# Attention staging buffers rebalanced: one rotary slot fewer, one query slot more, with query loads issued a unit earlier and the projection pairs reordered

A Trainium2 kernel in Tile, reviewed for correctness before it was run.

## The reference

~~~python
import jax, jax.numpy as jnp
from jax import lax
import numpy as np
D_MODEL = 2048
BATCH = 1
SEQ = 512
DEPTH = 1
DEC_BATCH = 1
DEC_SEQ = 256
PAST_LEN = 128
MIX_WIDTH = D_MODEL
F_WIDTH = MIX_WIDTH // 2
F_GROUPS = 8
F_CH = F_WIDTH // F_GROUPS
A_WIDTH = MIX_WIDTH - F_WIDTH
HEAD_DIM = 64
N_Q_HEADS = A_WIDTH // HEAD_DIM
N_KV_HEADS = 4
GQA_GROUP = N_Q_HEADS // N_KV_HEADS
KV_WIDTH = N_KV_HEADS * HEAD_DIM
IN_WIDTH = F_WIDTH + A_WIDTH + 2 * KV_WIDTH
WINDOW = 128
BLOCK = 128
ROPE_THETA = 10000.0
D_FF = 4 * D_MODEL
EPS = 1e-6
NEG_INF = -1e30
kernel_name = "hymba_fnet_swa_encoder"
def rmsnorm(x, g):
    xf = x.astype(jnp.float32)
    y = xf * lax.rsqrt(jnp.mean(xf * xf, axis=-1, keepdims=True) + EPS)
    return (y * g.astype(jnp.float32)).astype(x.dtype)
def rope_tables(seq_len):
    inv_freq = 1.0 / (ROPE_THETA ** (jnp.arange(0, HEAD_DIM, 2, dtype=jnp.float32) / HEAD_DIM))
    pos = jnp.arange(seq_len, dtype=jnp.float32)
    ang = pos[:, None] * inv_freq[None, :]
    ang = jnp.concatenate([ang, ang], axis=-1)
    return jnp.cos(ang), jnp.sin(ang)
def apply_rope(x, cos, sin):
    half = HEAD_DIM // 2
    x1, x2 = x[..., :half], x[..., half:]
    rot = jnp.concatenate([-x2, x1], axis=-1)
    c = cos[None, :, None, :].astype(x.dtype)
    s = sin[None, :, None, :].astype(x.dtype)
    return x * c + rot * s
def fourier_mix(zf, w_f):
    spec = jnp.fft.fft2(zf.astype(jnp.float32), axes=(1, 3), norm='ortho')
    re = spec.real.astype(zf.dtype)
    return jnp.einsum('bsgc,gcd->bsgd', re, w_f)
def window_attention(q, k, v, sink):
    B, S = q.shape[0], q.shape[1]
    nb = S // BLOCK
    qb = q.reshape(B, nb, BLOCK, N_KV_HEADS, GQA_GROUP, HEAD_DIM)
    pad = ((0, 0), (BLOCK, BLOCK), (0, 0), (0, 0))
    kp = jnp.pad(k, pad).reshape(B, nb + 2, BLOCK, N_KV_HEADS, HEAD_DIM)
    vp = jnp.pad(v, pad).reshape(B, nb + 2, BLOCK, N_KV_HEADS, HEAD_DIM)
    kb = jnp.concatenate([kp[:, :-2], kp[:, 1:-1], kp[:, 2:]], axis=2)
    vb = jnp.concatenate([vp[:, :-2], vp[:, 1:-1], vp[:, 2:]], axis=2)
    scale = HEAD_DIM ** -0.5
    s = jnp.einsum('bnqhgd,bnkhd->bnhgqk', qb, kb).astype(jnp.float32) * scale
    blk = jnp.arange(nb)[:, None] * BLOCK
    qpos = blk + jnp.arange(BLOCK)[None, :]
    kpos = blk - BLOCK + jnp.arange(3 * BLOCK)[None, :]
    valid = (jnp.abs(qpos[:, :, None] - kpos[:, None, :]) <= WINDOW) \
        & (kpos >= 0)[:, None, :] & (kpos < S)[:, None, :]
    s = jnp.where(valid[None, :, None, None, :, :], s, NEG_INF)
    sink_l = sink.astype(jnp.float32).reshape(N_KV_HEADS, GQA_GROUP)[None, None, :, :, None, None]
    m = jnp.maximum(jnp.max(s, axis=-1, keepdims=True), sink_l)
    p = jnp.exp(s - m)
    p = p / (jnp.sum(p, axis=-1, keepdims=True) + jnp.exp(sink_l - m))
    o = jnp.einsum('bnhgqk,bnkhd->bnqhgd', p.astype(v.dtype), vb)
    return o.reshape(B, S, N_Q_HEADS, HEAD_DIM)
def hybrid_layer(x, ln_mix_g, w_in, w_fourier, attn_sink, out_norm_fourier_g,
                 out_norm_attn_g, w_out, ln_mlp_g, w_up, w_down):
    B, S, _ = x.shape
    h = rmsnorm(x, ln_mix_g)
    z = h @ w_in
    o1 = F_WIDTH
    o2 = o1 + A_WIDTH
    o3 = o2 + KV_WIDTH
    zf = z[..., :o1].reshape(B, S, F_GROUPS, F_CH)
    q = z[..., o1:o2].reshape(B, S, N_Q_HEADS, HEAD_DIM)
    k = z[..., o2:o3].reshape(B, S, N_KV_HEADS, HEAD_DIM)
    v = z[..., o3:].reshape(B, S, N_KV_HEADS, HEAD_DIM)
    of = fourier_mix(zf, w_fourier).reshape(B, S, F_WIDTH)
    cos, sin = rope_tables(S)
    q = apply_rope(q, cos, sin)
    k = apply_rope(k, cos, sin)
    oa = window_attention(q, k, v, attn_sink).reshape(B, S, A_WIDTH)
    mixed = jnp.concatenate([rmsnorm(of, out_norm_fourier_g), rmsnorm(oa, out_norm_attn_g)], axis=-1)
    x = x + mixed @ w_out
    h = rmsnorm(x, ln_mlp_g)
    u = jax.nn.relu(h @ w_up)
    x = x + (u * u) @ w_down
    return x
def setup_inputs(seed: int = 0) -> dict:
    key = jax.random.key(seed)
    ks = jax.random.split(key, 16)
    f32 = jnp.float32
    nrm = lambda k, shape, s: jax.random.normal(k, shape, f32) * s
    return {
        'x_prompt': nrm(ks[0], (BATCH, SEQ, D_MODEL), 1.0),
        'x_sample': nrm(ks[1], (DEC_BATCH, DEC_SEQ, D_MODEL), 1.0),
        'ln_mix_g': 1.0 + nrm(ks[2], (DEPTH, D_MODEL), 0.02),
        'w_in': nrm(ks[3], (DEPTH, D_MODEL, IN_WIDTH), D_MODEL ** -0.5),
        'w_fourier': nrm(ks[4], (DEPTH, F_GROUPS, F_CH, F_CH), F_CH ** -0.5),
        'attn_sink': nrm(ks[5], (DEPTH, N_Q_HEADS), 0.5),
        'out_norm_fourier_g': 1.0 + nrm(ks[6], (DEPTH, F_WIDTH), 0.02),
        'out_norm_attn_g': 1.0 + nrm(ks[7], (DEPTH, A_WIDTH), 0.02),
        'w_out': nrm(ks[8], (DEPTH, MIX_WIDTH, D_MODEL), MIX_WIDTH ** -0.5),
        'ln_mlp_g': 1.0 + nrm(ks[9], (DEPTH, D_MODEL), 0.02),
        'w_up': nrm(ks[10], (DEPTH, D_MODEL, D_FF), D_MODEL ** -0.5),
        'w_down': nrm(ks[11], (DEPTH, D_FF, D_MODEL), D_FF ** -0.5),
        'ln_final_g': 1.0 + nrm(ks[12], (D_MODEL,), 0.02),
    }
def trunk(x, ln_mix_g, w_in, w_fourier, attn_sink, out_norm_fourier_g,
          out_norm_attn_g, w_out, ln_mlp_g, w_up, w_down, ln_final_g):
    for l in range(DEPTH):
        x = hybrid_layer(x, ln_mix_g[l], w_in[l], w_fourier[l], attn_sink[l],
                         out_norm_fourier_g[l], out_norm_attn_g[l], w_out[l],
                         ln_mlp_g[l], w_up[l], w_down[l])
    return rmsnorm(x, ln_final_g)
def reference(x_prompt, x_sample, ln_mix_g, w_in, w_fourier, attn_sink,
              out_norm_fourier_g, out_norm_attn_g, w_out, ln_mlp_g, w_up,
              w_down, ln_final_g):
    y_prompt = trunk(x_prompt, ln_mix_g, w_in, w_fourier, attn_sink, out_norm_fourier_g,
                     out_norm_attn_g, w_out, ln_mlp_g, w_up, w_down, ln_final_g)
    y_sample = trunk(x_sample, ln_mix_g, w_in, w_fourier, attn_sink, out_norm_fourier_g,
                     out_norm_attn_g, w_out, ln_mlp_g, w_up, w_down, ln_final_g)
    return (y_prompt, y_sample)
_drawn_inputs = setup_inputs
def setup_inputs(seed=0):
    import zlib
    import numpy as np
    out = dict(_drawn_inputs(seed))
    spreads = {}
    factors = {'attn_sink': 8.0,
     'out_norm_fourier_g': 5.141,
     'out_norm_attn_g': 5.351,
     'ln_mlp_g': 3.671,
     'ln_final_g': 2.914}
    for name, (base, spread) in spreads.items():
        noise = np.random.default_rng([zlib.crc32(name.encode()), seed]).standard_normal(out[name].shape)
        drawn = base * np.exp(spread * noise) if base else spread * noise
        out[name] = __import__('jax').numpy.asarray(drawn.astype(out[name].dtype))
    for name, factor in factors.items():
        out[name] = (out[name] * factor).astype(out[name].dtype)
    return out
~~~

## The kernel before

This version passed the check below.

Parts that the change does not touch are left out, as marked.

~~~python
import heapq
import math
from contextlib import ExitStack
import numpy as np
import concourse.bass as bass
import concourse.tile as tile
from concourse import mybir
from concourse._compat import with_exitstack
F32 = mybir.dt.float32
F32R = mybir.dt.float32r
BF16 = mybir.dt.bfloat16
AF = mybir.ActivationFunctionType
ALU = mybir.AluOpType
AX = mybir.AxisListType
PSUM = bass.MemoryType.PSUM
DRAM = bass.MemoryType.DRAM
P = 128
D = 2048
SEQ = 512
DSEQ = 256
T = SEQ + DSEQ
NM = T // P
NK = D // P
DFF = 8192
NFF = DFF // P
FG = 8
NH = 16
NKV = 4
HD = 64
IN_W = 2560
EPS = 1e-6
HALF = T // 2
NEG = -1e30
@with_exitstack
def hybrid_encoder(ctx: ExitStack, tc: tile.TileContext, a: dict):
# ... lines 36 to 39 left out
    cpool = ctx.enter_context(tc.tile_pool(name="cpool", bufs=1))
    wpool = ctx.enter_context(tc.tile_pool(name="wpool", bufs=1))
    dpool = ctx.enter_context(tc.tile_pool(name="dpool", bufs=1, space=DRAM))
    ident = cpool.tile([P, P], F32, tag="ident", name="ident")
    ones = cpool.tile([P, P], F32, tag="ones", name="ones")
    nc.vector.memset(ones[:], 1.0)
    mhalf = cpool.tile([P, 8], F32, tag="mhalf", name="mhalf")
    nc.vector.memset(mhalf[:], -0.5)
    def edge(pool):
        pool.tile([P, 56], F32, tag="edge", name="edge")
    def stat(name, w=NM):
        return cpool.tile([P, w], F32, tag=name, name=name)
# ... lines 52 to 60 left out
    def wload(src, na, nb, pool=wpool, bufs=2):
        raw = pool.tile([P, na, nb], F32, tag="raw", name="raw", bufs=bufs)
        nc.sync.dma_start(raw[:], src)
        return raw
    def wsplit(raw, g=None):
        hi = wpool.tile(raw.shape, F32R, tag="wh", name="wh", bufs=4)
        lo = wpool.tile(raw.shape, F32R, tag="wl", name="wl", bufs=4)
# ... lines 68 to 88 left out
    zf_d = [dpool.tile([P, T], F32, tag=f"zf{i}", name=f"zf{i}") for i in range(FG)]
    zs_d = [dpool.tile([2 * P, T], F32, tag=f"zs{i}", name=f"zs{i}") for i in range(2)]
    kr_d = dpool.tile([4 * P, T], F32, tag="k", name="k")
    qr_d = [[dpool.tile([2 * P, T], F32, tag=f"q{c}{i}", name=f"q{c}{i}") for c in "hl"] for i in range(NKV)]
    of_d = dpool.tile([FG * P, T], F32, tag="of", name="ofd")
    oa_d = [dpool.tile([NH * HD, P], F32, tag=f"oa{i}", name=f"oad{i}") for i in range(NM)]
    y1_d = [[dpool.tile([P, 512], F32, tag=f"y1_{m}_{n}", name=f"y1_{m}_{n}") for n in range(4)] for m in range(NM)]
    x1_d = [[dpool.tile([P, 512], F32, tag=f"x1_{m}_{n}", name=f"x1_{m}_{n}") for n in range(4)] for m in range(NM)]
    w1_d = {x: [[dpool.tile([P, 4, 256], F32, tag=f"{x}{g}{e}", name=f"{x}{g}{e}") for e in range(2)] for g in range(2)] for x in ("s1", "s2")}
    b11_d = [dpool.tile([P, 8, HALF], F32, tag=f"b11{o}", name=f"b11{o}") for o in "hl"]
    s_d = [[dpool.tile([P, 2, HALF], F32, tag=f"s{i}_{j}", name=f"sd{i}_{j}") for j in range(NFF // 4)] for i in range(7)]
    gall = cpool.tile([P, 3 * NK], F32, tag="gall", name="gall")
# ... lines 101 to 106 left out
    def scale_rows(tmp_pool, ps, g, bufs=None):
        tmp = tmp_pool.tile([P, 4, P], F32, tag="tmp", name="tmp", bufs=bufs)
# ... lines 109 to 117 left out
    def out_load(i):
# ... lines 119 to 121 left out
        if 4 <= i < 20 and j >= 2:
            raws[i] = ap_.tile([P, FG, P], F32, tag="ofr", name="raw", bufs=2)[:].rearrange("p (a b) t -> p a (b t)", a=2)
# ... lines 124 to 126 left out
    def out_split(i, more=True):
# ... lines 128 to 130 left out
        if i >= 4:
            i += 4 if i + 4 < 20 or i < 18 else 2 if i >= 20 else len(out_seq)
        else:
            i += 2 if more else len(out_seq)
        if i < len(out_seq):
            out_load(i)
    of_raw = {}
    def load_of(m, tiles=None):
        of_raw[m] = tiles or [
            op.tile([P, FG, P], F32, tag=f"of{'hl'[m - 1]}-1", name="ofr")
            if m < 3 else ap_.tile([P, FG, P], F32, tag="ofr", name="ofr", bufs=2)
# ... lines 142 to 147 left out
    vp = vctx.enter_context(tc.tile_pool(name="vp", bufs=1, side="right", reuse_waits="tile"))
    vhl = vp.tile([P, NM, NKV, 2, HD], F32R, tag="vhl", name="vhl")
    edge(vp)
    kctx = ExitStack()
    with ExitStack() as ph:
        hp = ph.enter_context(tc.tile_pool(name="hp", bufs=1, reuse_waits="tile"))
        pp = ph.enter_context(tc.tile_pool(name="pp1", bufs=4, space=PSUM))
        xr = [[hp.tile([P, 8, HALF], F32, tag=f"xr{k}{t}", name=f"xr{k}{t}") for t in range(2)] for k in range(2)]
        xs = [hp.tile([P, 2, 8, HALF], F32R, tag=f"xs{i}", name=f"xs{i}") for i in range(2)]
        rb = hp.tile([P, T], F32, tag="rb", name="rb")
# ... lines 158 to 160 left out
        take7 = {"a11": (0, 0, 0), "s1": (1, 1, 0), "s2": (0, 1, 0), "s3": (1, 1, 1), "a22": (1, 0, 2), "s4": (0, 1, 1), "a12": (0, 0, 1)}
        NP7 = 4 * len(names7)
        raw7, w7, ps7, c7, put7 = {}, {}, {}, {}, []
        def load7(n):
# ... lines 165 to 168 left out
            for i, x in enumerate(terms7.get(s, (s,))[:2]):
                if n < 2 or i > 0:
                    raw = wpool.tile([P, 4, 256], F32, tag="raw", name="raw", bufs=2)
                else:
                    raw = hq["p"].tile([P, 4, 256], F32, tag="wr", name="wr", bufs=5)
# ... lines 174 to 189 left out
        def high7(n):
# ... lines 191 to 193 left out
            wh = wpool.tile([P, 4, 256], F32R, tag="wh", name="wh", bufs=4)
            nc.scalar.activation(wh[:], x[:], AF.Copy)
            w7[n] = wh
        def low7(n):
# ... lines 198 to 200 left out
            wl = wpool.tile([P, 4, 256], F32R, tag="wl", name="wl", bufs=4)
            nc.vector.tensor_tensor(out=wl[:], in0=x[:], in1=f32(wh[:]), op=ALU.subtract)
            w7[n] = (wh, wl)
        def product7(n):
# ... lines 205 to 208 left out
            if e == 0 and opens:
                for r in range(2):
                    ps7[bank, g, r] = pp.tile([P, 512], F32, **(dict(tag="f", bufs=4) if bank == "Y" and 2 * g + r < 4 else dict(tag="ps", bufs=4)), name="p7")
# ... lines 212 to 220 left out
        def out7(n):
# ... lines 222 to 227 left out
            for r in range(2):
# ... lines 229 to 232 left out
                else:
                    z = hq["p"].tile([P, HALF], F32, tag=f"z{c}{t}", name="z7", bufs=2 if how else 4)
# ... lines 235 to 251 left out
        def place(x, k, t):
            fx[x] = hp.tile([P, 8, HALF], F32R, tag=f"xr{k}{t}", name=f"xf{k}{t}")[:]
        def difference(e):
            fx["d"] = hq["p"].tile([P, 4, HALF], F32, tag="d7", name="d7")[:]
# ... lines 256 to 289 left out
        with tc.tile_pool(name="xp", bufs=2, reuse_waits="tile") as xp:
            wv = [xp.tile([P, 4, 256], F32, tag="raw", name="raw", bufs=4) for _ in range(4)]
            places = xs[1][:].rearrange("p o k t -> p (o k t)").rearrange("p (r o i t) -> p r o i t", r=6, o=2, i=4)
            places = [places[:, i] for i in range(6)]
            places += [xp.tile([P, 2, 4, P], F32R, tag="vt", name="vt", bufs=2)[:] for _ in range(2)]
            xhl = {}
            def load_x(m):
                xt = xp.tile([P, D], F32, tag="xt", name=f"xt{m}", bufs=3)
                if m < 2:
                    for q in range(4):
                        qs = slice(q * 512, (q + 1) * 512)
                        nc.sync.dma_start(xt[:, qs], x_rows(m)[:, qs])
                else:
                    nc.sync.dma_start(xt[:], x_rows(m))
# ... lines 304 to 307 left out
            def v_proj(m, between=None):
                pv = pp.tile([P, 512], F32, tag="f", bufs=4, name="pv")
                high = [(0, 0, j) for j in range(4)]
                low = [(1, 0, j) for j in range(4)], [(0, 1, j) for j in range(4)]
                if between is not None:
                    seq = [x for pair in zip(high, low[0]) for x in pair] + low[1]
                else:
                    seq = [x for three in zip(high, low[1], low[0]) for x in three]
# ... lines 316 to 325 left out
            def row_scale(m):
                dg = xp.tile([P, P], F32, tag="dg", name="dg", bufs=1)
# ... lines 328 to 330 left out
                pb = pp.tile([P, 512], F32, tag="f", bufs=4, name="pb")
# ... lines 332 to 335 left out
            gt = xp.tile([2 * 32, P], F32, tag="gt", name="gt", bufs=1)
# ... lines 337 to 341 left out
            def gains(r, n, c0):
                pg = pp.tile([P, 512], F32, tag="f", bufs=4, name="pg")
# ... lines 344 to 353 left out
            def four(m):
                pts = [pp.tile([P, 512], F32, tag="ps", bufs=4, name="pt") for _ in range(4)]
# ... lines 356 to 385 left out
            def idle(n):
                pw = pp.tile([P, 512], F32, tag="f", bufs=4, name="pw")
# ... lines 388 to 429 left out
        with tc.tile_pool(name="hq", bufs=1, reuse_waits="tile") as hq["p"], tc.manual_schedule(
# ... lines 431 to 450 left out
        fp = fctx.enter_context(tc.tile_pool(name="fp", bufs=1, reuse_waits="tile"))
        cc = fp.tile([P, 2, P], F32, tag="cc", name="cc")
        ssf = fp.tile([P, T], F32, tag="ssf", name="ssf")
        fst = {}
        def load_group(g):
            wf = fp.tile([P, P], F32, tag="wf", name="wf", bufs=2)
            nc.sync.dma_start(wf[:], a["w_fourier"][g])
            z = fp.tile([P, T], F32, tag="zf", name="zf", bufs=2)
# ... lines 459 to 462 left out
        tabh = fp.tile([P, 4, 256], F32R, tag="tabh", name="tabh")
        tabl = fp.tile([P, 4, 256], F32R, tag="tabl", name="tabl")
        for i in range(2):
            tab = fp.tile([P, 2, 256], F32, tag="zf", name="tab", bufs=2)
            nc.sync.dma_start(tab[:], a["c_pos"][:, 2 * i : 2 * i + 2, :])
            split(tabh[:, 2 * i : 2 * i + 2, :], tabl[:, 2 * i : 2 * i + 2, :], tab[:])
        def fold(g):
            z, wf = fst.pop(g)
            nc.vector.tensor_tensor(out=z[:], in0=z[:], in1=rb[:], op=ALU.mult)
            pc = pp.tile([P, 512], F32, tag="f", bufs=4, name="pc")
            cw = fp.tile([P, 2, 2, P], F32R, tag="cw", name="cw", bufs=2)
# ... lines 474 to 476 left out
            e = fp.tile([P, 320], F32, tag="fe", name="fe")
            o = fp.tile([P, 256], F32, tag="fo", name="fo")
            s = fp.tile([P, 6, P], F32, tag="fs", name="fs")
# ... lines 480 to 494 left out
            sh = fp.tile([P, 6, P], F32R, tag="sh", name="sh")
            sl = fp.tile([P, 6, P], F32R, tag="sl", name="sl")
            split(sh[:], sl[:], s[:])
            ah = fp.tile([P, 6, P], F32R, tag="ah", name="ah")
            al = fp.tile([P, 6, P], F32R, tag="al", name="al")
            fst[g] = (sh, sl, cw, ah, al)
        def stage1(g, b):
            sh, sl, cw, ah, al = fst[g]
            pa = pp.tile([P, 512], F32, tag="f", bufs=4, name="pa")
            if b == 0:
# ... lines 505 to 508 left out
                t = fp.tile([P, 2, P], F32, tag="ft", name="ft")
# ... lines 510 to 528 left out
        def stage2(g):
            ah, al = fst.pop(g)[3:]
            pe = pp.tile([P, 512], F32, tag="f", bufs=4, name="pe")
            pz = pp.tile([P, 512], F32, tag="f", bufs=4, name="pz2")
# ... lines 533 to 536 left out
            of = fp.tile([P, T], F32, tag="of", name="of")
# ... lines 538 to 543 left out
            else:
                sq = fp.tile([P, T], F32, tag="zf", name="sq", bufs=2)
# ... lines 546 to 549 left out
        def fourier_norm():
            ps_r = pp.tile([P, 512], F32, tag="f", bufs=4, name="ps_r")
            for m in range(NM):
                nc.tensor.matmul(ps_r[:, m : m + 1], ssf[:, m * P : (m + 1) * P], ones[:, 0:1], start=True, stop=True)
            rsqrt_of(r1[:], ps_r[:, :NM], FG * P, NM)
            fctx.close()
            zo["p"] = ph.enter_context(tc.tile_pool(name="zo", bufs=1, reuse_waits="tile"))
        zo = {}
        kt = {}
        def open_attention():
            kp = kt["kp"] = kctx.enter_context(tc.tile_pool(name="kp", bufs=1, side="right", reuse_waits="tile"))
            for name, shape, src in (
                ("mask", [P, 384], a["c_mask"]), ("cosr", [P, T], a["c_cos"]), ("sinr", [P, T], a["c_sin"]),
                ("sink", [P, 64], a["attn_sink"].partition_broadcast(P)),
            ):
                kt[name] = kp.tile(shape, F32, tag=name, name=name)
                nc.sync.dma_start(kt[name][:, : src.shape[1]], src)
            for t in (kt["cosr"][:], kt["sinr"][:]):
                nc.vector.tensor_tensor(out=t, in0=t, in1=rb[:], op=ALU.mult)
            kt["kd"] = kp.tile([P, NKV, T], F32R, tag="kd", name="kd")
        zt = {}
        t_zl, t_zp = 1.1, 1.9
        def z_tile(pair):
            zt[pair] = zo["p"].tile([P, 2, T], F32, tag="zs", name="zs") if pair in (2, 3) else kt["kp"].tile([P, 2, T], F32, tag="zs", name="zs", bufs=2)
        def load_z(pair):
            z_tile(pair)
            nc.sync.dma_start(zt[pair][:], zs_d[pair][:].rearrange("(b p) t -> p b t", p=P))
        ys = {}
        def cross(pair, s):
            ts = slice(s * 256, (s + 1) * 256)
            y = ys[pair, s] = kt["kp"].tile([P, 2, 256], F32, tag="zy", name="zy", bufs=2)
            for b in range(2):
                nc.gpsimd.tensor_tensor(out=y[:, b], in0=zt[pair][:, 1 - b, ts], in1=kt["sinr"][:, ts], op=ALU.mult)
        def turned(pair, s):
            ts = slice(s * 256, (s + 1) * 256)
            z, y = zt[pair][:, :, ts], ys.pop((pair, s))
            cb = kt["cosr"][:, ts].rearrange("p (o t) -> p o t", o=1).to_broadcast([P, 2, 256])
            nc.vector.tensor_tensor(out=z, in0=z, in1=cb, op=ALU.mult)
            for b, op in enumerate((ALU.subtract, ALU.add)):
                nc.vector.tensor_tensor(out=z[:, b], in0=z[:, b], in1=y[:, b], op=op)
        def parts(pair, s, when=lambda dt, fn: fn()):
            ts = slice(s * 256, (s + 1) * 256)
            z = zt[pair][:, :, ts]
            out, scale = ([kr_d[o * 2 * P : (o + 1) * 2 * P] for o in range(2)], None) if pair == 0 else (qr_d[order[pair]], HD ** -0.5)
            if pair == len(cols) - 1:
                hi = kt["kp"].tile([P, 2, 256], F32R, tag="zy", name="zh", bufs=2)
            else:
                hi = kt["kp"].tile([P, 2, 4, P], F32R, tag="qs", name="zh", bufs=2)[:, 0].rearrange("p (b h) t -> p b (h t)", b=2)
            put = lambda o, x: nc.scalar.dma_start(out[o][:, ts].rearrange("(b p) t -> p b t", p=P), x)
            if scale is None:
                nc.scalar.activation(hi[:], z, AF.Copy)
                low = lambda: nc.vector.tensor_tensor(out=z.bitcast(F32R), in0=z, in1=f32(hi[:]), op=ALU.subtract)
            else:
                nc.scalar.activation(hi[:], z, AF.Copy, scale=scale)
                low = lambda: nc.vector.scalar_tensor_tensor(
                    out=z.bitcast(F32R), in0=z, scalar=scale, in1=f32(hi[:]), op0=ALU.mult, op1=ALU.subtract
                )
            put(0, f32(hi[:]))
            when(t_zl, low)
            when(t_zp, lambda: put(1, z))
        def load_k():
            nc.sync.dma_start(f32(kt["kd"][:]), kr_d[:].rearrange("(p h) t -> p h t", h=NKV))
        units = [(b, g) for b in range(NM) for g in range(NKV)]
        state = {}
        def load_q(u):
            b, g = units[u]
            t0 = slice(b * P, (b + 1) * P)
            qs = kt["kp"].tile([P, 2, 4, P], F32R, tag="qs", name="qs", bufs=2)
            state[u] = {"qs": qs}
            for i in range(2):
                for o in range(2):
                    nc.sync.dma_start(f32(qs[i * HD : (i + 1) * HD, o]), qr_d[g][o][:, t0].rearrange("(d h) t -> d h t", h=4))
        todo = {}
        def after(piece, fn):
            todo.setdefault(piece, []).append(fn)
        for g in range(FG):
            p0 = (0.5, 1.5, 2.5, 3.5, 4.5, 5.5, 6.5, 7.5)[g]
            if g > 0:
                after(p0 - 1, lambda g=g: load_group(g))
            after(p0, lambda g=g: fold(g))
            for b in range(3):
                after(p0 + 1 + (b == 2) * 0.5, lambda g=g, b=b: stage1(g, b))
            after(p0 + 2, lambda g=g: stage2(g))
        after(10, fourier_norm)
        after(10, open_attention)
        cols = [2048, 1536, 1024, 1280, 1792]
        order = [None, 2, 0, 1, 3]
        for pair, t, ahead in ((0, 10.5, 10), (2, 11.5, None), (1, 13.5, 11), (3, 15, None)):
            if ahead is not None:
                after(ahead, lambda pair=pair: load_z(pair))
            for s in range(3):
                after(t + s // 2 * 0.5, lambda pair=pair, s=s: cross(pair, s))
                after(t + 0.5 + s // 2 * 0.5, lambda pair=pair, s=s: (turned(pair, s), parts(pair, s)))
        after(15, load_k)
        for u in range(2):
            after(17.5 + 0.5 * u, lambda u=u: load_q(u))
        after(18, lambda: load_of(0, [kt["kp"].tile([P, 4, P], F32, tag="zy", name="ofr", bufs=2) for _ in range(2)]))
        n_in = 4 * len(cols)
        in_raw, in_w = {}, {}
        def piece_load(p):
            if p < n_in:
                j, c0 = p % 4, cols[p // 4]
                in_raw[p] = wload(w_in[:, 4 * j : 4 * j + 4, c0 : c0 + 256], 4, 256)
            elif p < n_in + 2:
                out_load(p - n_in)
        def piece_split(p):
            if p < n_in:
                raw = in_raw.pop(p)
                wh, wl = in_w[p] = [wpool.tile([P, 4, 256], F32R, tag=f"w{c}", name=f"w{c}", bufs=4) for c in "hl"]
                hi, lo = (w[:].rearrange("p i (d h) -> p i h d", h=4) for w in (wh, wl))
                split(hi, lo, raw[:].rearrange("p i (h d) -> p i h d", h=4))
                piece_load(p + 2)
            else:
                out_split(p - n_in, p - n_in < 2)
        with tc.manual_schedule(engines={mybir.EngineType.SP}):
# ... lines 665 to 669 left out
        for piece in range(n_in):
            pair, j = divmod(piece, 4)
            if piece == 19:
                last.enter_context(tc.manual_schedule(engines={mybir.EngineType.SP, mybir.EngineType.Activation, mybir.EngineType.DVE, mybir.EngineType.Pool}))
            if j == 0:
                ps = [[pp.tile([P, 512], F32, tag="ps", bufs=4, name="pz") for _ in range(2)] for _ in range(2)]
            piece_split(piece + 2)
            wh, wl = in_w.pop(piece)
            for c in range(2):
# ... lines 679 to 687 left out
                if j == 3:
                    if c == 0 and pair >= 2:
                        z_tile(pair)
                    if pair < 2:
                        zs = fp.tile([P, T], F32, tag="zs", name="zs", bufs=2)
                        put = [zs[:, :HALF], zs[:, HALF:]]
                    else:
                        put = [zt[pair][:, c, s * HALF : (s + 1) * HALF] for s in range(2)]
                    for s in range(2):
                        (nc.vector.tensor_copy if piece == n_in - 1 and c == 1 else nc.scalar.copy)(put[s], ps[c][s][:, :HALF])
                    if pair < 2:
                        nc.scalar.dma_start(zs_d[pair][c * P : (c + 1) * P, :], zs[:])
                    if piece == n_in - 1 and c == 0:
                        piece_split(piece + 3)
# ... lines 702 to 708 left out
    op = out_ctx.enter_context(tc.tile_pool(name="op", bufs=1, reuse_waits="tile"))
    att = ExitStack()
    ap_ = att.enter_context(tc.tile_pool(name="att", bufs=2, reuse_waits="tile"))
    pp3 = att.enter_context(tc.tile_pool(name="pp3", bufs=1, space=PSUM, reuse_waits="tile"))
    mask, sink, kd = (kt[c] for c in ("mask", "sink", "kd"))
    def key_blocks(b):
        lo, hi = (0, 3) if b < 4 else (4, 5)
        return max(lo, b - 1), min(hi, b + 1)
    def qk(u, heads):
        b, g = units[u]
        k0, k1 = key_blocks(b)
        nk = (k1 - k0 + 1) * P
        st = state[u]
        for h in heads:
            s = tiles.pop("s", None) or pp3.tile([P, 512], F32, tag="s", name="s", bufs=3)
            st[f"s{h}"] = s
            for o in range(2):
                nc.tensor.matmul(s[:, :nk], st["qs"][:, 1 - o, h, :], kd[:, g, k0 * P : k0 * P + nk], start=(o == 0), stop=(o == 1))
    def row_max(u, heads):
        b, g = units[u]
        k0, k1 = key_blocks(b)
        nk = (k1 - k0 + 1) * P
        off = (k0 - b + 1) * P
        st = state[u]
        if heads[0] == 0:
            for x, w in (("mx", 4), ("nm", 4), ("rs", 4), ("es", 4), ("p", 4 * 384)):
                st[x] = ap_.tile([P, w], F32, tag=x, name=x)
# ... lines 736 to 747 left out
    def exps(u, heads):
        b, g = units[u]
        k0, k1 = key_blocks(b)
        nk = (k1 - k0 + 1) * P
# ... lines 752 to 759 left out
    def normalize(u):
        k0, k1 = key_blocks(units[u][0])
        nk = (k1 - k0 + 1) * P
        st = state[u]
# ... lines 764 to 771 left out
    def trans(u, kb):
        st = state[u]
        k0, k1 = key_blocks(units[u][0])
        if k0 + kb > k1:
            return
        pt = tiles.pop("t", None) or pp3.tile([P, 512], F32, tag="t", name="t", bufs=3)
        for h in range(4):
            nc.tensor.transpose(pt[:, h * P : (h + 1) * P], st["p"][:, h, kb * P : (kb + 1) * P], ident[:])
        th = ap_.tile([P, 512], F32R, tag="th", name="th", bufs=4)
        tl = ap_.tile([P, 512], F32R, tag="tl", name="tl", bufs=4)
# ... lines 782 to 784 left out
    def pv(u, kb):
        b, g = units[u]
        k0, k1 = key_blocks(b)
        if k0 + kb > k1:
            return
        st = state[u]
        if kb == 0:
            st["o"] = pp3.tile([P, 512], F32, tag="t", name="o", bufs=3)
# ... lines 793 to 800 left out
        if last:
            os = ap_.tile([HD, 4 * P], F32, tag="os", name="os", bufs=2)
# ... lines 803 to 816 left out
    def oa_tiles(m):
        oa[m] = [
            op.tile([P, 8, P], F32R, tag=f"of{c}{m - 1}", name=f"oa{c}{m}") for c in "hl"
        ] + [op.tile([P, P], F32, tag=f"sr{m}", name="sr")]
    def load_oa(m, when=lambda dt, fn: fn(), spare=None):
        oa_tiles(m)
        oh, ol, sr = oa[m]
        if spare is None:
            raws = [op.tile([P, 4, P], F32, tag="oar", name="oar", bufs=2)[:] for _ in range(2)]
# ... lines 826 to 842 left out
    t_trans, d_trans, t_th, t_tl, t_pv, d_pv, t_ob, t_os, t_put = 9.2, 1.05, 1.2, 1.4, 16.2, 0, 0.5, -0.6, 2.2
    t_w, t_of, t_xc, t_y, t_oa, t_oa0, t_oa1, t_lq = 42.05, 7.45, -0.05, 2.7, 67, 4.2, 4.95, 1.5
    t_low = {2: 3.3}
    t_cross, t_turn, t_parts = (0, 0.1, 52), (3, 6, 56), (8.7, 9.8, 58.2)
    t_sq, t_red, t_w3, d_w, t_of1, t_of2, t_lof, t_la = 6.7, 7.9, 1.65, 2.15, 3, 6.5, 15.2, 1
    events, clock = [], [0.0, 0]
    def at(t, fn):
        clock[1] += 1
        heapq.heappush(events, (t, clock[1], fn))
    def later(dt, fn):
        at(clock[0] + dt, fn)
    def run_events(t):
        while events and events[0][0] <= t:
            clock[0], _, fn = heapq.heappop(events)
            fn()
    for u in range(len(units)):
        t = pace * u + t_first
        for h in range(4):
            dt = t_qk + d_qk * h
            at(t + dt, lambda u=u, h=h: qk(u, (h,)))
            at(t + dt + t_max, lambda u=u, h=h: row_max(u, (h,)))
            at(t + dt + t_exp, lambda u=u, h=h: exps(u, (h,)))
        at(t + t_norm, lambda u=u: normalize(u))
        if u + 2 < len(units):
            at(t + t_lq + 2 * (u == 1), lambda u=u: load_q(u + 2))
        for kb in range(3):
            at(t + t_trans + d_trans * kb, lambda u=u, kb=kb: trans(u, kb))
            at(t + t_pv + d_pv * kb, lambda u=u, kb=kb: pv(u, kb))
    for s in range(3):
        at(t_cross[s], lambda s=s: cross(len(cols) - 1, s))
        at(t_turn[s], lambda s=s: turned(len(cols) - 1, s))
        at(t_parts[s], lambda s=s: parts(len(cols) - 1, s, later))
    at(t_oa, lambda: load_oa(0, later))
    for m in range(1, NM - 1):
        at(8 * (18 + m) - t_la, lambda m=m: load_oa(m, later))
    def split_of(m):
        for i, raw in enumerate(of_raw[m]):
            w = raw.shape[1]
            hi, lo = (ofs[m][o][:, w * i : w * i + w, :] for o in range(2))
            nc.scalar.activation(hi, raw[:], AF.Copy)
            low = lambda hi=hi, lo=lo, raw=raw: nc.vector.tensor_tensor(out=lo, in0=raw[:], in1=f32(hi), op=ALU.subtract)
            if m in t_low:
                later(t_low[m], low)
            else:
                low()
# ... lines 888 to 901 left out
    ofs = [[op.tile([P, FG, P], F32R, tag=f"of{c}{m}", name=f"of{c}{m}") for c in "hl"] for m in range(NM)]
# ... lines 903 to 913 left out
    if True:
        tiles = {"s": pp3.tile([P, 512], F32, tag="s", name="s", bufs=3), "mm": pp3.tile([P, 512], F32, tag="mm", name="pm", bufs=2), "t": pp3.tile([P, 512], F32, tag="t", name="t", bufs=3)}
        run_events(-0.5)
        for n in range(4):
            for m in range(NM):
                ps = tiles.pop("mm", None) or pp3.tile([P, 512], F32, tag="mm", name="pm", bufs=2)
# ... lines 920 to 924 left out
                xc = ap_.tile([P, 512], F32, tag="xc", name="xc", bufs=2)
# ... lines 926 to 933 left out
    tp = tctx.enter_context(tc.tile_pool(name="tp", bufs=1, side="right", reuse_waits="tile"))
    xf = tp.tile([P, 7, 2, 4, HALF], F32R, tag="xf", name="xf")
    edge(tp)
    xq_d = dpool.tile([P, 4, 4, HALF], F32, tag="xq", name="xq")
    x2_d = [dpool.tile([P, 2, 4, HALF], F32, tag=f"x2_{i}", name=f"x2_{i}") for i in range(7)]
    bctx = ExitStack()
    bp = bctx.enter_context(tc.tile_pool(name="bp", bufs=1, side="right", reuse_waits="tile"))
# ... lines 941 to 943 left out
    def x1_factors(pt, n, mp, when=lambda dt, fn: fn()):
        cx = bp.tile([P, 8, 2, P], F32, tag="cx", name="cx", bufs=2)
# ... lines 946 to 966 left out
    NG = DFF // 512
    steps = (("a11", 0, "X"), ("a12", 1, "Z"), ("s2", 5, "X"), ("s1", 3, "Y"), ("s3", 4, "X"), ("s4", 2, "Y"), ("a22", 6, "X"))
    first_of = {"X": 0, "Z": 1, "Y": 3}
    a21_d = [dpool.tile([P, 2, HALF], F32, tag=f"a21_{g}", name=f"a21_{g}") for g in range(NG)]
    p_d = [[dpool.tile([P, 2, HALF], F32, tag=f"p{q}_{g}", name=f"pd{q}_{g}") for g in range(NG)] for q in range(4)]
    units = [(0, g) for g in range(NG)] + [(1, g) for g in (NG - 1, *range(NG - 1))]
    uw, uo, ux, ups = {}, {}, {}, {}
    C11, C12, C22, C21 = range(4)
    def up_load(u, name):
        if u >= len(units):
            return
        kh, g = units[u]
        c, par = int(name[1]) - 1, int(name[2]) - 1
        pool, tag, bufs = (wpool, "raw", 2) if c == 0 else (up, "ur", 4)
        raw = pool.tile([P, 4, 256], F32, tag=tag, name="ur", bufs=bufs)
# ... lines 982 to 984 left out
    def up_sum(u, s):
        name = steps[s][0]
        op_ = lambda out, x, y, op: nc.vector.tensor_tensor(out=uw[u, out][:], in0=uw[u, x][:], in1=uw[u, y][:], op=op)
        if s == 1:
            uw[u, "s1"] = up.tile([P, 4, 256], F32, tag="sx", name="sx", bufs=2)
            op_("s1", "a21", "a22", ALU.add)
        elif s == 2:
            uw[u, "s2"] = up.tile([P, 4, 256], F32, tag="sx", name="sx", bufs=2)
# ... lines 993 to 999 left out
    def up_high(u, s):
        raw = uw[u, steps[s][0]]
        wh = wpool.tile([P, 4, 256], F32R, tag="wh", name="wh", bufs=4)
        nc.scalar.activation(wh[:], raw[:], AF.Copy)
        ux[u, s] = (raw, wh)
    def up_low(u, s):
        raw, wh = ux[u, s]
        wl = wpool.tile([P, 4, 256], F32R, tag="wl", name="wl", bufs=4)
        nc.vector.tensor_tensor(out=wl[:], in0=raw[:], in1=f32(wh[:]), op=ALU.subtract)
        ux[u, s] = (wh, wl)
    def up_product(u, s):
        kh, g = units[u]
        _, f, bank = steps[s]
        if s == first_of[bank]:
            ups[u, bank] = pp.tile([P, 2, 512], F32, tag="ps", name="pu")
# ... lines 1015 to 1026 left out
    def up_tile(u, q, load=False):
        o = uo[u, q] = up.tile([P, 2, HALF], F32, tag="o", name="o", bufs=8)
        if load:
            nc.gpsimd.dma_start(o[:], p_d[q][units[u][1]][:])
        return o
    def up_take(u, q, bank, how):
# ... lines 1033 to 1038 left out
    def up_put(u, q):
        nc.scalar.dma_start(p_d[q][units[u][1]][:], uo.pop((u, q))[:])
    def up_relu2(u, q, dst):
        o = uo[u, q][:]
        nc.scalar.activation(o, o, AF.Relu)
        nc.scalar.activation(o, o, AF.Square)
        if dst:
            nc.scalar.dma_start(dst[units[u][1]][:], o)
    def up_left(u, i, x, y, op):
        sm = uo[u, {6: C22, 4: C11}[i]] if u == len(units) - 1 and i in (4, 6) else up.tile([P, 2, HALF], F32, tag="sm", name="sm", bufs=3)
        nc.vector.tensor_tensor(out=sm[:], in0=uo[u, x][:], in1=uo[u, y][:], op=op)
        (nc.gpsimd if u == len(units) - 1 else nc.scalar).dma_start(s_d[i][units[u][1]][:], sm[:])
    def up_out(u, s):
        if units[u][0] == 0:
            q, bank, how = ((C11, "X", "copy"), (C11, "Z", "add"), (C12, "X", "copy"), (C22, "Y", "copy"), (C22, "X", "add"), (C12, "Y", "add"), (C21, "X", "copy"))[s]
            up_take(u, q, bank, how)
# ... lines 1055 to 1061 left out
    def up_after(u, s):
        if u < 0 or units[u][0] == 0:
            return
        if s == 0:
# ... lines 1066 to 1073 left out
    def up_step(u, s):
        q = 7 * u + s
        at = lambda d: divmod(q + d, 7)
        more = lambda d: q + d < 7 * len(units)
        if more(2):
            up_low(*at(2))
# ... lines 1080 to 1091 left out
        v = u if s == 0 else u + 1
        if NG < v < len(units) and s in (0, 4, 5, 6):
            up_tile(v, {4: C11, 5: C12, 6: C22, 0: C21}[s], True)
        i, o = divmod(q - 7 * (NG - 3) - 2, 2)
        if i in (0, 1):
            if (i, o) == (0, 0):
                right.append(up_ctx.enter_context(tc.tile_pool(name="xs", bufs=2, side="right", reuse_waits="tile")))
            if o == 0:
                right[1].append(right[2].tile([P, 2, 4, HALF], F32R, tag="xs", name="xs"))
# ... lines 1101 to 1108 left out
    def x2_load(i):
        for c in range(2):
            xq[i, c] = up.tile([P, 2, HALF], F32, tag="o", name="xq", bufs=8)
            nc.gpsimd.dma_start(xq[i, c][:], xq_d[:, 2 * c : 2 * c + 2, i, :])
    def x2_sums(i):
        ta, tb = (up.tile([P, 2, HALF], F32, tag="o", name="xt", bufs=8) for _ in range(2))
# ... lines 1115 to 1121 left out
    def x2_split(i):
        fs, src = xq[i].pop(0)
        hi, lo = (up.tile([P, 2, HALF], F32R, tag="sm", name="xhl", bufs=3) for _ in range(2))
        split(hi[:, : len(fs)], lo[:, : len(fs)], src)
        for j, f in enumerate(fs):
            for o, x in enumerate((hi, lo)):
# ... lines 1128 to 1136 left out
    with tc.tile_pool(name="pp4", bufs=1, space=PSUM, reuse_waits="tile") as pq, tc.manual_schedule(
        engines={mybir.EngineType.Activation, mybir.EngineType.DVE, mybir.EngineType.Pool, mybir.EngineType.SP}
    ):
        yps = {}
        def turn_loads(half):
            n, mp = divmod(half, 3)
            if half:
                yp = op.tile([P, 2, 512], F32, tag=f"of{'hl'[half % 2]}5", name="yp")[:]
# ... lines 1145 to 1148 left out
            for s, m in enumerate((mp, mp + 3)):
                nc.sync.dma_start(yp[:, s, :], y1_d[m][n][:])
                pool, tag, bufs = ((bp, "xr", 1), (op, "oar", 2))[s]
                xr = pool.tile([P, 4, P], F32, tag=tag, name="xr", bufs=bufs)
# ... lines 1153 to 1160 left out
        def row_factors(mp):
            pr = pq.tile([P, 512], F32, tag="pr", name="pr", bufs=2)
# ... lines 1163 to 1166 left out
        def x1_rows(n, mp, yp, outs):
# ... lines 1168 to 1178 left out
            def factors():
                pt = pq.tile([P, 2, 512], F32, tag="pt", name="ptx", bufs=1)
# ... lines 1181 to 1190 left out
        spare = bp.tile([P, 8, 2, P], F32, tag="cx", name="cx", bufs=2)
# ... lines 1192 to 1203 left out
        for n in range(4):
            pieces = out_w[1, n]
            for mp in range(3):
                outs = []
                half = 3 * n + mp
                pm = pq.tile([P, 2, 512], F32, tag="mm", name="pm", bufs=2)
# ... lines 1210 to 1216 left out
    pp = ctx.enter_context(tc.tile_pool(name="pp5", bufs=4, space=PSUM, reuse_waits="tile"))
    manual = ctx.enter_context(tc.manual_schedule(engines={mybir.EngineType.Activation, mybir.EngineType.DVE}))
    pts = [(pp.tile([P, 2, 512], F32, tag="ps", name="ptx"), n, mp) for n, mp, _ in pending]
# ... lines 1220 to 1225 left out
    up = up_ctx.enter_context(tc.tile_pool(name="up", bufs=1, reuse_waits="tile"))
# ... lines 1227 to 1244 left out
    def down_piece(k, q, h, keep=False):
        kk = k % HP
        apart = kk // 4 == (0 if (q, h) == (1, 1) else 1 if (q, h, keep) == (0, 0, True) else -1)
        if apart and kk % 4 < 2:
            raw = wpool.tile([P, 1024], F32, tag="raw", name="rw", bufs=2)
        elif apart:
            raw = ep["p"].tile([P, 1024], F32, tag="re", name="re", bufs=2)
        else:
            raw = ep["p"].tile([P, 1024], F32, tag="rd", name="rd", bufs=16)
# ... lines 1254 to 1271 left out
    def square(m, n):
        jk = ep["p"].tile([P, 512], F32, tag="jk", name="jk", bufs=1)
# ... lines 1274 to 1284 left out
    def last_rows(u, ps):
# ... lines 1286 to 1288 left out
        jk = ep["p"].tile([P, 512], F32, tag="jk", name="jk", bufs=1)
# ... lines 1290 to 1294 left out
        pq = pp.tile([P, 2, 512], F32, tag="ps", name="pdq")
# ... lines 1296 to 1344 left out
    def factor_tile(u, what):
        dt = F32R if what in ("sh", "sl") else F32
        if u == 0:
            return up.tile([P, 2, HALF], dt, tag="o", name="o" + what, bufs=8)
        return ep["p"].tile([P, 2, HALF], dt, tag=what, name=what, bufs=2 if what == "s2" else 3)
# ... lines 1350 to 1357 left out
    def sums(u):
# ... lines 1359 to 1363 left out
        for t, o in ws:
            if o is not None:
                add(t, o, ALU.subtract if i in (2, 3) else ALU.add)
            wh = wpool.tile([P, 1024], F32R, tag="wh", name="wh", bufs=4)
            wl = wpool.tile([P, 1024], F32R, tag="wl", name="wl", bufs=4)
            nc.scalar.activation(wh[:], t[:], AF.Copy)
            whl.append((wh, wl, t))
        if len(ss) > 1:
            add(ss[0], ss[1], ALU.add)
        nc.scalar.activation(sh[:], ss[0][:], AF.Copy)
# ... lines 1374 to 1397 left out
    HP = NFF // 4
    kept, parts, ep = {}, {}, {}
    dunits = [(kh, i, j) for kh in range(2) for i in order for j in range(HP // 2)]
    UL = len(units) - 1
    for u in range(len(units)):
        for s in range(2 if u == 0 else 0, 7):
            up_step(u, s)
# ... lines 1405 to 1415 left out
    ps = [pp.tile([P, 2, 512], F32, tag="ps", name="pd") for _ in range(3)]
# ... lines 1417 to 1425 left out
    epool = ep["p"] = ctx.enter_context(tc.tile_pool(name="ep", bufs=1, reuse_waits="tile"))
    hold = lambda tag, n, dt=F32: epool.tile([P, 2, HALF] if tag != "re" else [P, 1024], dt, tag=tag, name=tag, bufs=n)
    hold("re", 2)
    hold("sr", 3)
    epool.tile([P, 512], F32, tag="jk", name="jk")
    acc = [[None, None] for m in range(NM)]
    for i in range(2 * NM):
# ... lines 1433 to 1435 left out
        acc[i // 2][i % 2] = epool.tile([P, 1024], F32, tag=f"acc{i}", name=f"acc{i}")
    acc4 = lambda m, n: acc[m][n // 2][:, n % 2 * 512 : (n % 2 + 1) * 512]
    ep["gf"] = epool.tile([P, D], F32, tag="gf", name="gf")
# ... lines 1439 to 1442 left out
    for u, (kh, i, j) in enumerate(dunits):
        if j == 0 and u > 0:
            ps = [pp.tile([P, 2, 512], F32, tag="ps", name="pd") for _ in range(3)]
            ps = [x[:].rearrange("p a b -> p (a b)") for x in ps]
        final = kh == 1 and i == order[-1]
        last = j == HP // 2 - 1
        if u + 3 < len(dunits):
            loads(u + 3)
        if 1 <= u <= NM:
            for n in range(4):
                nc.gpsimd.dma_start(acc4(u - 1, n), x1_d[u - 1][n][:])
        if u == NM + 1:
            nc.gpsimd.dma_start(ep["gf"][:], a["ln_final_g"].partition_broadcast(P))
        if u + 1 < len(dunits):
            lows(u + 1)
        for fn in beside[i][j] if kh == 1 and i in beside else ():
# ... lines 1459 to 1496 left out
        if behind is not None:
            behind(2)
            behind = None
        if u + 2 < len(dunits):
            sums(u + 2)
        if last and not final:
# ... lines 1503 to 1529 left out
_INS = [
# ... lines 1531 to 1533 left out
_OUTS = {"y_prompt": (SEQ, D), "y_sample": (DSEQ, D)}
def kernel(**inputs):
# ... lines 1536 to 1544 left out
    for name, v in given.items():
        v = np.ascontiguousarray(v)
        arrays[f"in_{name}"] = v
        aps[name] = nc.dram_tensor(f"in_{name}", v.shape, mybir.dt.from_np(v.dtype), kind="ExternalInput").ap()
    for name, shape in _OUTS.items():
        aps[name] = nc.dram_tensor(f"out_{name}", shape, F32, kind="ExternalOutput").ap()
# ... lines 1551 to 1556 left out
~~~

## The change

The change gives the staged attention queries a third slot, so each unit's hi and lo query blocks are fetched three units ahead instead of two. The space comes from the rotary staging tiles in `kp`, which go from two slots to one. To make that possible, pair 1 is loaded after pair 0 has finished and is rotated and split after pair 3. The first three query units are now loaded before the attention phase begins, and each later load follows the unit whose slot it takes.

~~~diff
--- before.py
+++ after.py
@@ -569,9 +569,9 @@
             kt["kd"] = kp.tile([P, NKV, T], F32R, tag="kd", name="kd")
         zt = {}
         t_zl, t_zp = 1.1, 1.9
         def z_tile(pair):
-            zt[pair] = zo["p"].tile([P, 2, T], F32, tag="zs", name="zs") if pair in (2, 3) else kt["kp"].tile([P, 2, T], F32, tag="zs", name="zs", bufs=2)
+            zt[pair] = zo["p"].tile([P, 2, T], F32, tag="zs", name="zs") if pair in (2, 3) else kt["kp"].tile([P, 2, T], F32, tag="zs", name="zs")
         def load_z(pair):
             z_tile(pair)
             nc.sync.dma_start(zt[pair][:], zs_d[pair][:].rearrange("(b p) t -> p b t", p=P))
         ys = {}
@@ -593,9 +593,9 @@
             out, scale = ([kr_d[o * 2 * P : (o + 1) * 2 * P] for o in range(2)], None) if pair == 0 else (qr_d[order[pair]], HD ** -0.5)
             if pair == len(cols) - 1:
                 hi = kt["kp"].tile([P, 2, 256], F32R, tag="zy", name="zh", bufs=2)
             else:
-                hi = kt["kp"].tile([P, 2, 4, P], F32R, tag="qs", name="zh", bufs=2)[:, 0].rearrange("p (b h) t -> p b (h t)", b=2)
+                hi = kt["kp"].tile([P, 2, 4, P], F32R, tag="qs", name="zh", bufs=3)[:, 0].rearrange("p (b h) t -> p b (h t)", b=2)
             put = lambda o, x: nc.scalar.dma_start(out[o][:, ts].rearrange("(b p) t -> p b t", p=P), x)
             if scale is None:
                 nc.scalar.activation(hi[:], z, AF.Copy)
                 low = lambda: nc.vector.tensor_tensor(out=z.bitcast(F32R), in0=z, in1=f32(hi[:]), op=ALU.subtract)
@@ -613,9 +613,9 @@
         state = {}
         def load_q(u):
             b, g = units[u]
             t0 = slice(b * P, (b + 1) * P)
-            qs = kt["kp"].tile([P, 2, 4, P], F32R, tag="qs", name="qs", bufs=2)
+            qs = kt["kp"].tile([P, 2, 4, P], F32R, tag="qs", name="qs", bufs=3)
             state[u] = {"qs": qs}
             for i in range(2):
                 for o in range(2):
                     nc.sync.dma_start(f32(qs[i * HD : (i + 1) * HD, o]), qr_d[g][o][:, t0].rearrange("(d h) t -> d h t", h=4))
@@ -633,16 +633,16 @@
         after(10, fourier_norm)
         after(10, open_attention)
         cols = [2048, 1536, 1024, 1280, 1792]
         order = [None, 2, 0, 1, 3]
-        for pair, t, ahead in ((0, 10.5, 10), (2, 11.5, None), (1, 13.5, 11), (3, 15, None)):
+        for pair, t, ahead in ((0, 10.5, 10), (2, 11.5, None), (3, 15, None), (1, 16.5, 12)):
             if ahead is not None:
                 after(ahead, lambda pair=pair: load_z(pair))
             for s in range(3):
                 after(t + s // 2 * 0.5, lambda pair=pair, s=s: cross(pair, s))
                 after(t + 0.5 + s // 2 * 0.5, lambda pair=pair, s=s: (turned(pair, s), parts(pair, s)))
         after(15, load_k)
-        for u in range(2):
+        for u in range(3):
             after(17.5 + 0.5 * u, lambda u=u: load_q(u))
         after(18, lambda: load_of(0, [kt["kp"].tile([P, 4, P], F32, tag="zy", name="ofr", bufs=2) for _ in range(2)]))
         n_in = 4 * len(cols)
         in_raw, in_w = {}, {}
@@ -862,10 +862,10 @@
             at(t + dt, lambda u=u, h=h: qk(u, (h,)))
             at(t + dt + t_max, lambda u=u, h=h: row_max(u, (h,)))
             at(t + dt + t_exp, lambda u=u, h=h: exps(u, (h,)))
         at(t + t_norm, lambda u=u: normalize(u))
-        if u + 2 < len(units):
-            at(t + t_lq + 2 * (u == 1), lambda u=u: load_q(u + 2))
+        if u + 3 < len(units):
+            at(t + t_lq + 2 * (u == 1), lambda u=u: load_q(u + 3))
         for kb in range(3):
             at(t + t_trans + d_trans * kb, lambda u=u, kb=kb: trans(u, kb))
             at(t + t_pv + d_pv * kb, lambda u=u, kb=kb: pv(u, kb))
     for s in range(3):
~~~

## The check

The check is the build for the chip, then a run in the instruction-level simulator with its race detector on. The run must end, and the outputs must be finite and agree with the reference within bounds. The ways it can end:

A. it passes
B. a data race: two accesses to the same memory (SBUF, PSUM or DRAM) that nothing orders, a PSUM bank conflict among them
C. a semaphore race: a wait that different increments can meet, or an increment or clear that is not ordered with a wait and can change what the wait sees
D. deadlock or hang: instructions wait on each other for ever, whether the build finds the cycle, the simulator stops, or the run times out
E. NaN or inf turns up in an output or on the way
F. wrong values: finite, but they differ from the reference by more than the check allows
G. a read of memory that was never written or still holds another tile's data, or an access out of bounds
H. the build refuses the kernel: no space, an operand or instruction that the hardware rules do not allow, or a check of the builder such as low-precision accumulation
I. the chip stops the program with an error

## The review, before the run

**Space.** In `kp`, tag `zs` is 2·768·4 = 6144 B and tag `qs` is 2·4·128·4 = 4096 B per partition. The sum goes from 2·6144 + 2·4096 = 20480 to 6144 + 3·4096 = 18432 B. The pool shrinks by 2 KiB. Both `tile()` sites of `qs` say `bufs=3`. Safe.

**`zs`, now one slot.** The writers in order are pair 0 (`load_z` at 10), pair 1 (`load_z` at 12) and pair 4 (`z_tile` at piece 19).
- Pair 0's last reader is the `put(1, z)` of `parts(0, 2)` at 11.5, before 12 in code.
- Pair 1 is crossed at 16.5 and 17, and its last `put` is traced at 17.5, before piece 19.
- Each reuse waits only on earlier code. SP may stall at 12, but no cycle forms. Pairs 2 and 3 live in `zo`.

**`zy`, two slots.** The last `turned(1, 2)` at 17.5 frees a slot before `load_of(0, ...)` at 18. Per pair, the cross/turned order is as before. Safe.

**`qs`, three slots.** The three `parts(1, s)` tiles take the ring at 17, 17 and 17.5. `load_q(0)`, `load_q(1)` and `load_q(2)` follow at 17.5, 18 and 18.5. `load_q(u + 3)` takes unit u's slot and waits for `qk(u)` on PE, which does not wait on that load. Safe as a ring.

**DRAM source of each query load.** With `order = [None, 2, 0, 1, 3]`:
- Unit 0 reads `qr_d[0]`, from pair 2 (12 to 12.5).
- Unit 1 reads `qr_d[1]`, from pair 3 (15.5 to 16).
- Unit 2 reads `qr_d[2]`, from pair 1 (17 to 17.5), before its load at 18.5. Safe.
- Unit 3 is `(b=0, g=3)` and reads `qr_d[3]`, from pair 4. Pair 4 is split only inside the attention events, so this is the doubtful place.

**Unit 3 in numbers.** `t_parts = (8.7, 9.8, 58.2)`. The first 256 tokens of `qr_d[3]` get their hi part at 8.7. The lo part comes through `when(t_zp, ...)` at 8.7 + 1.9 = 10.6.

Before the change, `load_q(3)` was scheduled by u = 1 at `pace + t_first + 1.5 + 2`. The term `2 * (u == 1)` delayed exactly this load. Now u = 0 schedules it at `t_first + 1.5`, a whole `pace` plus 2 earlier. The delay stays on u = 1, where it falls on unit 4, which does not need it.

The new time follows the writes only if `t_first >= 9.1`. `pace` and `t_first` are not shown. `8 * (18 + m)` gives about 8 ticks per output tile and 24 tiles, so 192 ticks for 24 units plus a tail of about 19 (`t_pv` 16.2, then the output steps). That puts `pace` near 7. The old special delay would hardly be needed had unit 1 already been loading past tick 16. A `t_first` near zero is far more likely, so the read is probably traced around tick 1 to 4, before any write of `qr_d[3]`.

The dependency tracker orders accesses by the order in which code issues them. It would make the later `put` wait for the load, not the reverse. The load then has no producer and fetches never-written DRAM. A race is therefore unlikely, since the pair is ordered, but the wrong way round.

**Later units of group 3.** Units 7, 11 and 15 use tokens below 512, long written. Unit 19 needs the third segment (58.2 + 1.9), and its load comes at about 16 paces. Safe.

**Numerics and PSUM.** Scales, dtypes, products and banks are untouched.

**Least trust:** `at(t + t_lq + 2 * (u == 1), lambda u=u: load_q(u + 3))` at u = 0. It could show up as an unwritten read or as NaN in the scores.

Chances: A 0.14, B 0.03, C 0.01, D 0.10, E 0.14, F 0.03, G 0.43, H 0.11, I 0.01.

Forecast: G

## The result

The version produced NaN or inf.

~~~text
NonfiniteError: qh3_87 has 32768 nan elements, 100%
~~~

## The repair

A later version passed the same check. Against the failing version:

~~~diff
--- before.py
+++ after.py
@@ -858,19 +858,19 @@
     for u in range(len(units)):
         t = pace * u + t_first
         for h in range(4):
             dt = t_qk + d_qk * h
             at(t + dt, lambda u=u, h=h: qk(u, (h,)))
             at(t + dt + t_max, lambda u=u, h=h: row_max(u, (h,)))
             at(t + dt + t_exp, lambda u=u, h=h: exps(u, (h,)))
         at(t + t_norm, lambda u=u: normalize(u))
         if u + 3 < len(units):
-            at(t + t_lq + 2 * (u == 1), lambda u=u: load_q(u + 3))
+            at(t + t_lq + {0: 9.4, 1: 3}.get(u, 0), lambda u=u: load_q(u + 3))
         for kb in range(3):
             at(t + t_trans + d_trans * kb, lambda u=u, kb=kb: trans(u, kb))
             at(t + t_pv + d_pv * kb, lambda u=u, kb=kb: pv(u, kb))
     for s in range(3):
         at(t_cross[s], lambda s=s: cross(len(cols) - 1, s))
         at(t_turn[s], lambda s=s: turned(len(cols) - 1, s))
         at(t_parts[s], lambda s=s: parts(len(cols) - 1, s, later))
     at(t_oa, lambda: load_oa(0, later))
     for m in range(1, NM - 1):
~~~

## Why

The failing read is the query load of unit 3, issued before anything has written its source.

**What the message names.** `qr_d` is built with `name=f"q{c}{i}"` for `c in "hl"`, so `qh3` is the hi half of `qr_d[3]`, shape [256, 768]. `load_q` reads `qr_d[g][o][:, t0].rearrange("(d h) t -> d h t", h=4)`, which is 64 · 4 · 128 = 32768 elements. That is the size in the message, and all of it is NaN. The simulator fills never-written memory with NaN, so no part of the 128-token block had been stored. Units run as `(b, g)` with four groups per block, so the first reader of group 3 is unit 3 = (0, 3).

**Who writes it, and when.** With `order = [None, 2, 0, 1, 3]`, `qr_d[3]` comes from pair 4. That pair is split only in the attention events, at `t_parts = (8.7, 9.8, 58.2)`. For tokens 0 to 255, `put(0, ...)` is issued at 8.7. `when(t_zp, ...)` issues the lo put at 8.7 + 1.9 = 10.6. These times do not depend on `t_first`.

**What the change moved.**
- Before, u = 1 issued `load_q(3)` at pace + `t_first` + 1.5 + 2. That version passed.
- After, `load_q(u + 3)` lets u = 0 issue it at `t_first` + 1.5. The term `2 * (u == 1)`, which had delayed this one load, now delays `load_q(4)`.
- `run_events` pops the heap by time, so the load is issued before the puts. Tile orders a pair of accesses as the code issues them. The later put therefore waits for the load, and the load waits for no writer of these bytes.

For the hi block to be wholly unwritten, `t_first` + 1.5 must not exceed 8.7, so `t_first` is at most 7.2.

**The repair.** `{0: 9.4, 1: 3}.get(u, 0)` puts `load_q(3)` at `t_first` + 1.5 + 9.4 = `t_first` + 10.9. That is behind the lo put at 10.6 if `t_first` is above −0.3, and the passing run fits this. Both puts now stand before the load in code order, so Tile makes the load wait for them. This is a cure: a true write-to-read dependency exists again. It still rests on hand-set times, and moving `t_parts`, `t_zp` or `t_first` can undo it.

The entry `1: 3` moves `load_q(4)`, unit (1, 0), which reads `qr_d[0]`, written before the attention events. It cannot remove this NaN. Whether it keeps `load_q(4)` behind `load_q(3)` or serves pacing is not settled, since `pace` is not printed.

The single `zs` slot, the third `qs` slot, the reordered pairs and `range(3)` stay in the repaired version and passed. The third slot only made the earlier load possible. The evidence does not show the exact `t_first`, nor whether `0: 9.4` alone would pass (not run).

## On a chip

Yes. By the code's order the load fetches `qr_d[3]` before the puts, so unit 3 would use whatever bytes that DRAM held, and unless those happened to be the right ones its four heads would be wrong for the first 128 prompt tokens, without any error necessarily being raised. This rests on the code; no page states what unwritten DRAM holds.

## The review in hindsight

The review found the cause and chose another letter. It named the line `at(t + t_lq + 2 * (u == 1), lambda u=u: load_q(u + 3))` at u = 0. It saw that the extra 2 had belonged to unit 3, set 8.7 and 10.6 against `t_first` + 1.5, and saw that the tracker would order the put behind the load. The repair changes exactly that term.

The sentence "The load then has no producer and fetches never-written DRAM" was right too. What went wrong is the step after it, which put the largest share, 0.43, on G. The review listed ways such a read could show itself but did not work out which one applies here. Each half of `qr_d[3]` is a tile of its own (`qh3`, `ql3`) in `dpool`, which is a DRAM pool. The simulator fills never-written memory with NaN, and for this float32 DRAM source the first sign is non-finite data. The review wrote "as NaN in the scores" among the possible outcomes and still gave E only 0.14.

Its checks of `zs`, `zy`, the `qs` ring and the DRAM sources of the other query units agree with the repair, which leaves the pools alone and, besides `load_q(3)`, moves `load_q(4)` by one tick. The review said that unit 4 does not need its delay; the repair raises that delay from 2 to 3, and the evidence does not show why.

## What to carry to other kernels

When a prefetch distance changes, look for terms keyed to a trip number, such as `2 * (u == 1)`: they may have been tuned for one particular load, and the delay that load needs must then be worked out again for its new issue time. For every load that is now issued earlier, find the last write of its DRAM source and compare the two in issue order, because Tile orders accesses as the code issues them and will not turn an early read into a wait for a later write. In this run, never-written DRAM read as float32 was reported as NaN.
